# A change to a kernel

A Trainium2 kernel in Tile. Each change is traced through the code before it is run; then its result is given, and at the end why.

## The inputs

From the reference program:

~~~python
D_MODEL = 1024
BATCH = 1
SEQ = 1024
DEPTH = 1
DEC_BATCH = 1
DEC_SEQ = 1024
PAST_LEN = 128
N_META = 16
GRID_W = 64
HEAD_DIM = 64
N_Q_HEADS = 8
N_KV_HEADS = 2
ATTN_WIDTH = N_Q_HEADS * HEAD_DIM
KV_WIDTH = N_KV_HEADS * HEAD_DIM
LRU_WIDTH = D_MODEL - ATTN_WIDTH
LRU_BLOCKS = 8
LRU_BLOCK_W = LRU_WIDTH // LRU_BLOCKS
IN_WIDTH = ATTN_WIDTH + 2 * KV_WIDTH + 2 * LRU_WIDTH
CONV_W = 4
CONV_LEFT = 2
LRU_C = 8.0
ROPE_AXIS_DIM = HEAD_DIM // 2
ROPE_THETA = 10000.0
Q_BLOCK = 128
FFN_HIDDEN = -(-8 * D_MODEL // (3 * 256)) * 256
EPS = 1e-6
kernel_name = "hymba_griffin_axial_gqa_encoder"
_drawn_inputs = setup_inputs
def setup_inputs(seed: int = 0) -> dict:
    key = jax.random.key(seed)
    ks = jax.random.split(key, 24)
    f32 = jnp.float32
    nrm = lambda k, shape, scale: scale * jax.random.normal(k, shape, f32)
    gain = lambda k, shape: 1.0 + 0.02 * jax.random.normal(k, shape, f32)
    u = jax.random.uniform(ks[14], (DEPTH, 2, LRU_WIDTH), f32, minval=0.9, maxval=0.999)
    s = u ** (1.0 / LRU_C)
    lru_lam = jnp.log(s) - jnp.log1p(-s)
    return {
        "x_prompt": jax.random.normal(ks[0], (BATCH, SEQ, D_MODEL), f32),
        "x_sample": jax.random.normal(ks[1], (DEC_BATCH, DEC_SEQ, D_MODEL), f32),
        "meta_tokens": nrm(ks[2], (N_META, D_MODEL), 1.0),
        "norm_mix_g": gain(ks[3], (DEPTH, D_MODEL)),
        "w_in": nrm(ks[4], (DEPTH, D_MODEL, IN_WIDTH), D_MODEL ** -0.5),
        "q_norm_g": gain(ks[5], (DEPTH, HEAD_DIM)),
        "k_norm_g": gain(ks[6], (DEPTH, HEAD_DIM)),
        "conv_w": nrm(ks[7], (DEPTH, CONV_W, LRU_WIDTH), CONV_W ** -0.5),
        "conv_b": nrm(ks[8], (DEPTH, LRU_WIDTH), 0.01),
        "lru_w_a": nrm(ks[9], (DEPTH, 2, LRU_BLOCKS, LRU_BLOCK_W, LRU_BLOCK_W), LRU_BLOCK_W ** -0.5),
        "lru_b_a": nrm(ks[10], (DEPTH, 2, LRU_WIDTH), 0.01),
        "lru_w_x": nrm(ks[11], (DEPTH, 2, LRU_BLOCKS, LRU_BLOCK_W, LRU_BLOCK_W), LRU_BLOCK_W ** -0.5),
        "lru_b_x": nrm(ks[12], (DEPTH, 2, LRU_WIDTH), 0.01),
        "lru_lam": lru_lam,
        "attn_out_g": gain(ks[15], (DEPTH, ATTN_WIDTH)),
        "lru_out_g": gain(ks[16], (DEPTH, LRU_WIDTH)),
        "w_out": nrm(ks[17], (DEPTH, D_MODEL, D_MODEL), D_MODEL ** -0.5),
        "norm_ffn_g": gain(ks[18], (DEPTH, D_MODEL)),
        "w_gate_up": nrm(ks[19], (DEPTH, D_MODEL, 2 * FFN_HIDDEN), D_MODEL ** -0.5),
        "w_down": nrm(ks[20], (DEPTH, FFN_HIDDEN, D_MODEL), FFN_HIDDEN ** -0.5),
        "final_norm_g": gain(ks[21], (D_MODEL,)),
    }
def setup_inputs(seed=0):
    import zlib
    import numpy as np
    out = dict(_drawn_inputs(seed))
    spreads = {}
    factors = {'q_norm_g': 4.66,
     'k_norm_g': 4.675,
     'lru_b_a': 21.95,
     'lru_b_x': 8.0,
     'attn_out_g': 14.993,
     'lru_out_g': 15.025,
     'norm_ffn_g': 5.18,
     'final_norm_g': 7.489}
    for name, (base, spread) in spreads.items():
        noise = np.random.default_rng([zlib.crc32(name.encode()), seed]).standard_normal(out[name].shape)
        drawn = base * np.exp(spread * noise) if base else spread * noise
        out[name] = __import__('jax').numpy.asarray(drawn.astype(out[name].dtype))
    for name, factor in factors.items():
        out[name] = (out[name] * factor).astype(out[name].dtype)
    return out
~~~

## The kernel

This version passes the check below. Parts that the changes do not touch are left out, as marked.

~~~python
from contextlib import ExitStack
import concourse.bass as bass
import concourse.tile as tile
from concourse import mybir
from concourse._compat import with_exitstack
from concourse.masks import make_identity
F32 = mybir.dt.float32
F32R = mybir.dt.float32r
AF = mybir.ActivationFunctionType
ALU = mybir.AluOpType
AX = mybir.AxisListType
PSUM = bass.MemoryType.PSUM
P = 128
D = 1024
KD = D // P
NT = 1024
TT = NT // P
NM = 16
L = NT + NM
# ... lines 20 to 22 left out
LW = 512
CT = LW // P
# ... lines 25 to 34 left out
def cols(ap):
    n = 1
    for d in ap.shape[1:]:
        n *= d
    return n
class Engine:
# ... lines 41 to 48 left out
    def __init__(self, eng, kind, plan):
        self.eng, self.kind, self.plan, self.free, self.sqrt = eng, kind, plan, 0.0, False
        self.cold, self.win, self.busy = True, 0, 0.0
# ... lines 52 to 59 left out
    def __getattr__(self, op):
        fn = getattr(self.eng, op)
        def emit(*args, **kw):
            plan = self.plan
# ... lines 64 to 68 left out
            ins = [a for a in aps if not any(a is o for o in aps[:1])]
# ... lines 70 to 101 left out
class Plan:
    LEAD = 0.3
    def __init__(self):
        self.now = self.end = self.dma = 0.0
        self.depth = 0
        self.tasks = []
        self.tiles = {}
        self.slots = {}
        self.last = {}
        self.bufs = {"rope_sm": 1, "_sm_": 4, "_ps_g_": 5, "_ps_d_": 3}
    @staticmethod
    def key(ap):
        dims = list(ap.ap)
        lo = ap.offset % dims[0][0] if dims[0][0] else ap.offset
        hi = lo + 1
# ... lines 117 to 155 left out
    def done(self, ins, outs, end):
# ... lines 157 to 174 left out
    def spawn(self, g, wait=0.0):
        self.tasks.append([self.now + wait, g])
        return g
    def tick(self, us=0.0):
        self.now += us
        for e in list(self.tasks):
            if e[0] <= self.now + 1e-6:
                end, self.end = self.end, 0.0
                self.depth += 1
                try:
                    wait = next(e[1])
                    e[0] = max(self.now + 0.05, self.end - self.LEAD) if wait is None else self.now + wait
                except StopIteration:
                    self.tasks.remove(e)
                self.depth -= 1
                self.end = max(self.end, end)
    def live(self, *gs):
        return any(e[1] is g for e in self.tasks for g in gs)
    def wait_for(self, cond):
        while not cond():
            self.now = max(self.now, min(e[0] for e in self.tasks))
            self.tick()
    def finish(self, *gs):
        self.wait_for(lambda: not self.live(*gs))
# ... lines 199 to 202 left out
def hymba_kernel(ctx, tc, ins, outs, dbg=None):
    nc = tc.nc
    plan = Plan()
# ... lines 206 to 208 left out
    spawn, tick, live, wait_for, finish, drain = (
        plan.spawn, plan.tick, plan.live, plan.wait_for, plan.finish, plan.drain)
    sb = ctx.enter_context(tc.tile_pool(name="sb", bufs=1))
    ctx.enter_context(tc.manual_schedule())
    def slot(tag, shape, dt=F32, name=None):
        return sb.tile(shape, dt, tag=tag, name=name or tag)
    def fv(ap):
        return ap.bitcast(F32)
    def dump(name, ap):
        if dbg is not None and name in dbg:
# ... lines 219 to 226 left out
    sm = ctx.enter_context(tc.tile_pool(name="sm", bufs=4))
# ... lines 228 to 230 left out
    meta_lru = sb.tile([P, CT, NM], F32, name="meta_lru")
# ... lines 232 to 244 left out
    def setup_rope(T_, arena):
        T_.rope_k = False
        arena2 = slot(S_Z[2], [P, 1024], name="setup2")
        gq_b = arena[:, 0:HD]
        sync.dma_start(out=gq_b, in_=bcast_rows(ins["q_norm_g"][0]))
        sync.dma_start(out=gk_b, in_=bcast_rows(ins["k_norm_g"][0]))
        rc = arena2[:, 0:512].rearrange("p (t d) -> p t d", d=HD)
        rs = arena2[:, 512:1024].rearrange("p (t d) -> p t d", d=HD)
        sync.dma_start(out=rc, in_=ins["rope"][0].rearrange("(t p) d -> p t d", p=P))
        sync.dma_start(out=rs, in_=ins["rope"][1].rearrange("(t p) d -> p t d", p=P))
        yield 8.0
        for nm, g, scale in (("k", gk_b, 1.0), ("q", gq_b, 0.125)):
            T_.rope_k = nm == "q"
            if nm == "q":
                yield 30.0
            gs = arena[:, 128:192] if nm == "q" else arena[:, 192:256]
            pool.tensor_scalar(gs, g, scale, None, ALU.mult)
            pool.tensor_tensor(ropeC[nm], rc, gs[:, None, :].to_broadcast([P, TT, HD]), ALU.mult)
            yield
            gv = gs.rearrange("p (a b c) -> p a b c", a=2, b=2)
            for a in range(2):
                for b in range(2):
                    c0 = a * 32 + b * 16
                    pool.tensor_tensor(
                        ropeS[nm][:, :, c0:c0 + 16],
                        rs[:, :, c0:c0 + 16],
                        gv[:, a, 1 - b, :][:, None, :].to_broadcast([P, TT, 16]),
                        ALU.mult,
                    )
                yield
    def setup_lru(arena):
# ... lines 276 to 307 left out
    def rstd(src_ss, n, width, cols=1):
# ... lines 309 to 313 left out
    class WStream:
        def __init__(self, items, lo_eng, hi_dve=False):
            self.hi_dve = hi_dve
            self.items = items
            self.n_load = 0
            self.n_split = 0
            self.raw = {}
            self.out = {}
            self.lo_eng = lo_eng
        def load(self):
            i = self.n_load
            if i >= len(self.items):
                return
            self.n_load += 1
            raw = slot(f"wr{i % 2}", [P, 4, 256], name="wraw")
            for dst, src in self.items[i]:
                sync.dma_start(out=raw[:, :, dst], in_=src)
            self.raw[i] = raw
        def split(self, hi=None, lo=None):
            i = self.n_split
            if i >= len(self.items):
                return
            self.n_split += 1
            raw = self.raw.pop(i)
            hi = slot(f"wh{i % 2}", [P, 4, 256], F32R, name="whi") if hi is None else hi
            lo = slot(f"wl{i % 2}", [P, 4, 256], F32R, name="wlo") if lo is None else lo
            if self.hi_dve and 4 <= i < 10:
                dve.tensor_copy(hi, raw)
            else:
                act.copy(hi, raw)
            self.lo_eng(i).tensor_tensor(lo, raw, fv(hi), ALU.subtract)
            self.out[i] = (hi, lo)
        def prime(self, n_split=1):
            self.load()
            self.load()
            for _ in range(n_split):
                self.split()
        def take(self, i, ahead=True):
            if ahead:
                while self.n_split < min(i + 2, len(self.items)):
                    self.split()
                    self.load()
            return self.out.pop(i)
    def wcols(w, kh, c0, n):
        return w[kh * 512:(kh + 1) * 512, c0:c0 + n].rearrange("(k p) c -> p k c", p=P)
    def mm3(out, lh, ll, rh, rl, first, last):
        pe.matmul(out, lhsT=lh, rhs=rh, start=first, stop=False)
        pe.matmul(out, lhsT=lh, rhs=rl, start=False, stop=False)
        pe.matmul(out, lhsT=ll, rhs=rh, start=False, stop=last)
    def chain(*gs):
        for g in gs:
            yield from g
    S_Q = [f"s{i}" for i in range(4)]
    S_Z = [f"s{i}" for i in range(4, 8)]
    S_K, S_C, S_CH, S_CL, S_XIN, S_GW, S_GR = (f"s{i}" for i in range(10, 17))
    w_in = ins["w_in"][0]
    w_out = ins["w_out"][0]
    def norm_task(src, dst, g_b, n):
        ss = sm.tile([P, 1], F32, tag="ss", name="ss")
        act.activation(dst[:n], src[:n], AF.Square, accum_out=ss[:n])
        yield
        r = rstd(ss[:n], n, D)
        yield
        dve.scalar_tensor_tensor(dst[:n], src[:n], r[:n], g_b[:n], ALU.mult, ALU.mult)
    def trans_half(mk, xn, xs, c0, n, hf):
        tp = mk([P, 4, P], "tp")
        for i in range(4):
            k = hf * 4 + i
            pe.transpose(tp[:, i, :n], xn[:n, k * P:(k + 1) * P], idf[:n, :n])
        hi, lo = xs[hf][:, :, c0:c0 + n], xs[2 + hf][:, :, c0:c0 + n]
        act.copy(hi, tp[:, :, :n])
        dve.tensor_tensor(lo, tp[:, :, :n], fv(hi), ALU.subtract)
    class Trunk:
# ... lines 387 to 403 stand in the diff
        T.xt = {}
        T.xn = {}
    def xs_alloc(T, hf):
        for i, tag in enumerate((T.xa, T.xb)[hf]):
            T.xs[hf + 2 * i] = slot(tag, [P, 4, L], F32R, name="xs" + tag)
    XT_TAGS, XN_TAGS = [S_CH, S_CL] + S_Q[0:2], [S_XIN, S_GW] + S_Q[2:4]
    def xload(T, t):
        T.xt[t] = slot(XT_TAGS[t % 4], [P, D], name="xt")
        sync.dma_start(out=T.xt[t], in_=T.x[t * P:(t + 1) * P, :])
    def xnorm(T, t):
        T.xn[t] = slot(XN_TAGS[t % 4], [P, D], name="xn")
        yield from norm_task(T.xt.pop(t), T.xn[t], T.g, P)
        if t + 4 < TT:
            xload(T, t + 4)
    def xload_all(T, ts):
        for t in ts:
            if t in (4, 5):
                if t == 4:
                    T.xv = slot("V", [P, 2, D], name="xv")
                T.xn[t] = T.xv[:, t - 4]
            else:
                T.xn[t] = slot((S_CH, S_CL, "s2", "s3", None, None, S_XIN, S_GW)[t], [P, D], name="xn")
            sync.dma_start(out=T.xn[t], in_=T.x[t * P:(t + 1) * P, :])
    def xnorm_all(T, ts, mk):
        for t in ts:
            ss = sm.tile([P, 2], F32, tag="ssf", name="ssx")
            for hf in range(2):
                act.activation(mk([P, 512], "jk"), T.xn[t][:, hf * 512:hf * 512 + 512], AF.Square,
                               accum_out=ss[:, hf:hf + 1])
            yield
            pool.tensor_tensor(ss[:, 0:1], ss[:, 0:1], ss[:, 1:2], ALU.add)
            r = rstd(ss[:, 0:1], P, D)
            yield
            dve.scalar_tensor_tensor(T.xn[t], T.xn[t], r, T.g, ALU.mult, ALU.mult)
            yield
            T.xdone.add(t)
    def xtrans_all(T, hf, ts, mk, gap):
        for t in ts:
            while t not in T.xdone:
                yield
            trans_half(mk, T.xn[t], T.xs, NM + t * P, P, hf)
            yield gap
    def p1(T, b):
        T.st = ExitStack()
        ps = T.ps = T.st.enter_context(tc.tile_pool(name="ps", bufs=1, space=PSUM))
        st = ExitStack()
        ps_a = st.enter_context(tc.tile_pool(name="ps_a", bufs=1, space=PSUM))
# ... lines 451 to 459 stand in the diff
            return xs[k // 4][:, k % 4], xs[2 + k // 4][:, k % 4]
        ktok = slot(S_K, [P, TT, P], name="ktok")
        vst = slot("V", [P, TT, NKV, P], F32R, name="vst")
        qtok = []
        def norm_rope(ps, dst, C, S, nt, H, tmp, prev, done):
            n = nt * H * HD
            while live(*prev):
                yield
            xnn, sq = tmp(n)
            act.activation(sq.rearrange("p (t d) -> p t d", t=nt), ps, AF.Square)
            yield
            ss = sm.tile([P, nt * H], F32, tag=f"ssh{nt * H}", name="ssh")
# ... lines 472 to 474 left out
            r = rstd(ss, P, HD, nt * H)
            yield
            for t in range(nt):
                dve.tensor_tensor(
                    xnn[:, t * H * HD:(t + 1) * H * HD].rearrange("p (h d) -> p h d", d=HD),
                    ps[:, t, :].rearrange("p (h d) -> p h d", d=HD),
                    r[:, t * H:(t + 1) * H][:, :, None].to_broadcast([P, H, HD]), ALU.mult)
            done.append(1)
            while b == 0 and not T.rope_k:
                yield
            def swapped(eng, bb):
                for t in range(nt):
                    sl = slice(t * H * HD, (t + 1) * H * HD)
# ... lines 488 to 502 left out
        r_tasks, r_done, live_c = [], {}, {}
# ... lines 504 to 516 left out
        def q_ropes():
# ... lines 518 to 522 left out
            for qc, t in ((1, 0), (0, 2), (1, 2), (0, 4), (1, 4), (0, 6), (1, 6)):
                while (qc, t) not in r_done:
                    yield
                yield from q_rope(qc, t, rope_tmp(lambda: sm.tile([P, D], F32, tag="rope", name="ropet", bufs=1)))
                yield ROPE_GAP
        def kv_post(ps, t, nt, tmp, prev):
            vs = ps[:, :, 128:256].rearrange("p t (v d) -> p t v d", v=NKV)
            act.copy(vst[:, t:t + nt, :, 0:HD], vs)
            yield
            dve.tensor_tensor(vst[:, t:t + nt, :, HD:P], vs, fv(vst[:, t:t + nt, :, 0:HD]), ALU.subtract)
            yield from norm_rope(ps[:, :, 0:128], ktok[:, t:t + nt, :], ropeC["k"][:, t:t + nt, :],
                                 ropeS["k"][:, t:t + nt, :], nt, NKV, tmp, prev,
                                 r_done.setdefault(t, []))
        def kv_meta_post(kp):
            vs = kp[:, 128:256].rearrange("p (v d) -> p v d", v=NKV)
            act.copy(vmeta[:, :, 0:HD], vs)
            yield
            dve.tensor_tensor(vmeta[:, :, HD:P], vs, fv(vmeta[:, :, 0:HD]), ALU.subtract)
            tmp = slot(S_Q[3], [P, 512], name="ropem")[:NM, 0:256]
            act.copy(tmp[:, 128:256], kp[:, 0:128])
            act.activation(tmp[:, 0:128], tmp[:, 128:256], AF.Square)
            yield
            ss = sm.tile([P, NKV], F32, tag="ssh2", name="ssh")
            dve.tensor_reduce(ss[:NM], tmp[:, 0:128].rearrange("p (h d) -> p h d", d=HD), AX.X, ALU.add)
            yield
            r = rstd(ss[:NM], NM, HD, NKV)
            yield
            for v in range(NKV):
                dve.scalar_tensor_tensor(
                    kmeta[:, v * HD:(v + 1) * HD], tmp[:, 128 + v * HD:128 + (v + 1) * HD],
                    r[:NM, v:v + 1], gk_b[:NM], ALU.mult, ALU.mult)
        def conv_done(ct):
            wait_for(lambda: ct in live_c)
            finish(live_c[ct])
        def tok_half(ps, c0, n, wh, wl, hf, first, last):
            for k in range(4):
                xh, xl = xk(hf * 4 + k)
                mm3(ps, xh[:, c0:c0 + n], xl[:, c0:c0 + n], wh[:, k, :], wl[:, k, :],
                    first and k == 0, last and k == 3)
        def q_mm(qc, wbase, order, ready):
            banks = []
            for kh in range(2):
                wh, wl = ws.take(wbase + kh)
                for t in range(TT):
                    i = t // 2
                    if kh == 0 and t % 2 == 0:
                        ready(order[i])
                        banks.append(bank(order[i], [P, 2, 256], "qp"))
                    tok_half(banks[i][:, t % 2, :], NM + t * P, P, wh, wl, kh,
                             kh == 0 and t % 2 == 0, kh == 1 and t % 2 == 1)
                    if t % 2 == 1 and kh == 1:
                        if not qtok:
                            wait_for(lambda: CT - 1 in live_g)
                            qtok.extend(slot(S_Q[i], [P, 2, 512], name=f"qtok{i}") for i in range(4))
# ... lines 577 to 650 stand in the diff
            more = slot("s2", [P, 2, 512], name="ltr")
            B_["ltr"] = [arena[:, 3 * NB_ + 512 * i:3 * NB_ + 512 * (i + 1)] for i in range(3)] + [more[:, 0], more[:, 1]]
            gwr = B_["gwr"] = slot(S_GR, [P, 4, P], name="gwr")
            pool.memset(gwr, 0.0)
            B_["ch"] = slot(S_CH, [P, L], F32R, name="ch")
            B_["cl"] = slot(S_CL, [P, L], F32R, name="cl")
            B_["gwt"] = slot(S_GW, [P, 2, 4, P], F32R, name="gwt")
            gw_load(0)
        def gw_load(ct):
            for e in range(2):
                for i, nm in enumerate(("lru_w_a", "lru_w_x")):
                    sync.dma_start(
                        out=B_["gwr"][e * 64:(e + 1) * 64, 2 * i:2 * i + 2, e * 64:(e + 1) * 64],
                        in_=ins[nm][0, :, 2 * ct + e].rearrange("d i j -> i d j"))
        def gate_task(ct, d, c0, c1):
            arena, la, lv, lw, ltr, ch, cl, gwt = (B_[k] for k in ("arena", "la", "lv", "lw", "ltr", "ch", "cl", "gwt"))
            n = c1 - c0
            o = c0 if d == 0 else NT + c0
            if n == NM:
                tr = arena[:, 8192 - NM:]
            else:
                tr = ltr[cnt[0] % (5 if ct < CT - 1 else 3)]
# ... lines 673 to 678 stand in the diff
                act.activation(dst, gp[:, :n], AF.Tanh, scale=0.5, bias=hb[:, d, ct:ct + 1])
            yield
            act.activation(a, tr, AF.Exp, scale=c2[:, d, ct:ct + 1], bias=c2[:, d, ct:ct + 1])
            act.activation(tr, tr, AF.Tanh, scale=c2n[:, d, ct:ct + 1], bias=c2n[:, d, ct:ct + 1])
            dve.scalar_tensor_tensor(v, v, 1.0, css[ct % 2][:, c0:c1], ALU.add, ALU.mult)
            yield
            pool.tensor_tensor(w_, a, a, ALU.mult)
            yield
            dve.scalar_tensor_tensor(w_, w_, 1.0, tr, ALU.add, ALU.mult)
        def conv_task(ct):
            xin, cs = xins[ct % 2], css[ct % 2]
            dve.tensor_scalar(cs, xin[:, 0:L], convw[:, ct, 0:1], convb[:, ct:ct + 1], ALU.mult, ALU.add)
            dve.scalar_tensor_tensor(cs, xin[:, 1:1 + L], convw[:, ct, 1:2], cs, ALU.mult, ALU.add)
            yield
            dve.scalar_tensor_tensor(cs, xin[:, 2:2 + L], convw[:, ct, 2:3], cs, ALU.mult, ALU.add)
            dve.scalar_tensor_tensor(cs, xin[:, 3:3 + L], convw[:, ct, 3:4], cs, ALU.mult, ALU.add)
            yield
        sf, sr = slice(0, L), slice(L, NB_)
        live_f, live_r, live_g, live_z = {}, {}, {}, {}
        def lru_task(ct):
# ... lines 699 to 708 stand in the diff
            la, lv, lw, ch, cl, gwt, gwr = (B_[k] for k in ("la", "lv", "lw", "ch", "cl", "gwt", "gwr"))
# ... lines 710 to 716 stand in the diff
            dve.tensor_tensor(cl, cs, fv(ch), ALU.subtract)
            yield
            live_g[ct] = []
            for i, (d, c0, c1) in enumerate([(0, 0, NM), (0, NM, NM + 512), (0, NM + 512, L),
                                             (1, NM + 512, L), (1, NM, NM + 512)]):
                if ct and i == 0:
                    while ct - 1 not in live_f or live(live_f[ct - 1]):
                        yield
                if ct and i == 3:
                    while ct - 1 not in live_r or live(live_r[ct - 1]):
                        yield
                while ct == CT - 1 and i > 3 and live(live_g[ct][i - 3]):
                    yield
                live_g[ct].append(spawn(gate_task(ct, d, c0, c1)))
                if i:
# ... lines 732 to 741 stand in the diff
                mul.tensor_tensor(lv[:, sf], lv[:, sf], lw[:, sf], ALU.mult)
                yield
                dve.tensor_tensor_scan(lv[:, 0:NM], la[:, 0:NM], lv[:, 0:NM], 0.0, ALU.mult, ALU.add)
                yield
                dve.tensor_tensor_scan(rec, la[:, NM:L], lv[:, NM:L], lv[:, NM - 1:NM], ALU.mult, ALU.add)
            def rev():
                yield
                mul.tensor_tensor(lv[:, sr], lv[:, sr], lw[:, sr], ALU.mult)
# ... lines 750 to 753 left out
                (pool if ct < CT - 1 else dve).tensor_tensor(rec, rec, lv[:, sr], ALU.add)
            live_f[ct] = spawn(fwd())
            live_r[ct] = spawn(rev())
            yield
            while live(live_f[ct], live_r[ct], *live_z[ct]):
                yield
            yield
            dve.scalar_tensor_tensor(z[ct], z[ct], 0.25, rec, ALU.mult, ALU.mult)
        def gelu_task(ct, o, r0):
            t = z[ct][:, r0:r0 + 512]
            act.activation(t, o, AF.Square, scale=GELU_A ** 0.5)
            yield
            dve.scalar_tensor_tensor(t, t, 1.0, o, ALU.add, ALU.mult)
            yield
            act.activation(t, t, AF.Tanh, scale=GELU_S)
# ... lines 769 to 808 stand in the diff
            zw = T.zw = [slot(t, [P, CT, NT], F32R, name="zw") for t in T.xa]
            zs = T.zs = slot("wl0", [P, NT], name="zs")
            zq = slot("wh0", [P, NT], name="zq")
            for ct in range(CT):
                while live(lru_tasks[ct]):
                    yield
                act.mul(zw[0][:, ct], z[ct], g_lru[:, ct:ct + 1])
                act.activation(zs if ct == 0 else zq, z[ct], AF.Square)
                yield
                dve.scalar_tensor_tensor(zw[1][:, ct], z[ct], g_lru[:, ct:ct + 1], fv(zw[0][:, ct]),
                                         ALU.mult, ALU.subtract)
                if ct:
                    dve.tensor_tensor(zs, zs, zq, ALU.add)
                T.n_z = ct + 1
                yield
        def h_task():
            while live(T.k_task, *lru_tasks):
                yield
            T.h = slot("H", [P, TT, D], name="h")
# ... lines 828 to 834 stand in the diff
            tps = []
            for c0 in (0, 512, 1024):
                tp = bank(f"a{c0 // 512}", [P, 512], "ktp")
                tps.append(tp)
                if c0 < NT:
                    for i in range(4):
                        pe.transpose(tp[:, i * P:(i + 1) * P], ktok[:, c0 // P + i, :], idf)
                else:
                    pe.transpose(tp[:, :NM], kmeta, idf[:NM, :NM])
            yield
            parts = []
            for i, tp in enumerate(tps):
                cc = slice(i * 512, min(i * 512 + 512, L))
                n = cc.stop - cc.start
                for v in range(NKV):
                    same = slice(v * HD, (v + 1) * HD)
                    act.copy(kh_[v][same, cc], tp[same, :n])
                    parts.append((v, same, slice((1 - v) * HD, (2 - v) * HD), cc, tp[same, :n]))
            for v, same, other, cc, src in parts:
# ... lines 854 to 869 stand in the diff
            pass
        T.q1 = q_mm(1, 12, ("d1", "t0", "t1", "d0"), ready)
        for kh, t in T.q1:
            if t == 0:
                T.k_task = spawn(k_prep())
                spawn(h_task())
            if t == TT - 1:
                break
        T.z_task = spawn(z_task())
        finish(T.k_task)
        st.close()
        T.r_done = r_done
        T.vst, T.qtok = vst, qtok
    def attention(T, b):
        vst, qtok, kh_, kl_ = T.vst, T.qtok, T.kh, T.kl
        bank, bank_t = T.bank, T.bank_t
        T.tset = (0, 1)
        S = T.st.enter_context(tc.tile_pool(name="ps_s", bufs=1, space=PSUM)).tile([P, 3, 512], F32, name="S")
        dve.memset(S[:, 2, 346:348], NEG)
        def out_block(aw, wt, t, c0, n, r, tmp=None):
            op = bank("d1", [P, 512], "op")[:, :n]
            cs_ = slice(c0, c0 + n)
            for ct in range(CT):
                a_h, a_l = aw(ct)
                w_h, w_l = wt(ct)
                mm3(op, a_h, a_l, w_h, w_l, ct == 0, ct == CT - 1)
                if ct < CT - 1 and (n == 512 or ct == 1):
                    yield
            if tmp is None:
                dve.scalar_tensor_tensor(T.h[:, t, cs_], op, r, T.h[:, t, cs_], ALU.mult, ALU.add)
            else:
                act.mul(tmp[:, c0 // 512], op, r)
# ... lines 902 to 908 left out
        def wl_split(ck, raw):
            hi = slot(("wh1", "s7")[ck % 2], [P, CT, 256], F32R, name="wLh")
            lo = slot(("wl1", "wl0")[ck % 2], [P, CT, 256], F32R, name="wLl")
# ... lines 912 to 916 left out
        def out_l():
# ... lines 918 to 932 left out
            for ck in range(4):
# ... lines 934 to 936 left out
                hi, lo = wl_t[ck]
# ... lines 938 to 951 left out
        T.l_done = False
# ... lines 953 to 969 left out
        def qs_prep(qb, pr):
            wait_for(lambda: len(T.r_done.get((pr // 2, qb * 2), "")) > 2)
# ... lines 972 to 1007 left out
        def p_trans(j, part):
            u = (j // 2) % 2
            pt = p_t[j][0]
            cols = slice((j % 2) * P, (j % 2 + 1) * P)
# ... lines 1012 to 1016 left out
            hi, lo = pt_b[u][:, 0, ks, cols], pt_b[u][:, 1, ks, cols]
# ... lines 1018 to 1076 left out
        T.n_pv = T.a_begun = T.a_done = T.n_x2 = T.n_sub = 0
# ... lines 1078 to 1093 left out
            g2 = sm.tile([P, D], F32, tag="rope", name="gffn", bufs=1)
# ... lines 1095 to 1145 left out
        for _ in pvs:
# ... lines 1147 to 1149 left out
        for _ in range(2):
            next(filler)
        T.ffn_begin()
        xs = T.x2s = [slot(t, [P, 4, NT], F32R, name="x2" + t) for t in T.xb]
        early = []
        for _ in filler:
# ... lines 1156 to 1160 left out
        T.n_early = len(early)
        dump(f"h1{b}", T.h)
        T.st.close()
    def ffn(T, b, nxt):
# ... lines 1165 to 1167 left out
        ps_g = st.enter_context(tc.tile_pool(name="ps_g", bufs=5, space=PSUM))
        ps_d = st.enter_context(tc.tile_pool(name="ps_d", bufs=3, space=PSUM))
        ws = T.ws2
        x2a = [slot(t, [P, 4, NT], F32R, name="x2" + t) for t in T.xa]
        xs = [T.x2s[0], x2a[0], T.x2s[1], x2a[1]]
        def x2t(hf, ts):
            for t in ts:
                wait_for(lambda: T.n_x2 > t)
                trans_half(lambda sh, nm: ps_d.tile(sh, F32, tag="d", name=nm), T.x2[t], xs, t * P, P, hf)
# ... lines 1177 to 1179 left out
        def wd_load(t):
            raw = slot((S_CH, S_CL)[t % 2], [P, D], name="wdraw")
            sync.dma_start(out=raw, in_=ins["w_down"][0, t * P:(t + 1) * P, :])
            if t % 3 == 1:
                both = slot("V", [P, 2, D], F32R, name="wdv")
                hi, lo = both[:, 0], both[:, 1]
            else:
                a_, b_ = ("s6", "s7") if t % 3 == 0 else (S_K, S_C)
                hi = slot(a_, [P, D], F32R, name="wdh")
                lo = slot(b_, [P, D], F32R, name="wdl")
# ... lines 1190 to 1192 left out
        def gu(t, side=iter(()), begin=lambda kh: None):
            accs = [ps_g.tile([P, 512], F32, tag="g", name="gu") for _ in range(4)]
            ah = slot(f"s{2 * (t % 3)}", [P, NT], F32R, name="acth")
            al = slot(f"s{2 * (t % 3) + 1}", [P, NT], F32R, name="actl")
            for kh in range(2):
                wh, wl = ws.take(2 * t + kh)
                begin(kh)
                for i in range(4):
                    w0 = (i % 2) * P
                    c0 = (i // 2) * 512
                    for k in range(4):
                        kk = kh * 4 + k
# ... lines 1205 to 1217 left out
        def down(ts, tmps=None):
            for t in range(TT):
                for hf in range(2):
                    op = ps_d.tile([P, 512], F32, tag="d", name="dn")
                    cs_ = slice(hf * 512, hf * 512 + 512)
                    for i, ht in enumerate(ts):
                        ah, al = act_t[ht]
                        wh, wl = wd_t[ht]
# ... lines 1226 to 1229 left out
                    else:
                        tmp = tmps[:, t % 2]
# ... lines 1232 to 1246 left out
        for _ in x2t(0, range(T.n_early, 4)):
            pass
        side = chain(x2t(0, range(4, 8)), x2t(1, range(8)))
        for _ in range(2):
# ... lines 1251 to 1291 left out
        if nxt is not None:
# ... lines 1293 to 1297 left out
            def rest():
                spawn(xnorm_all(nxt, (6, 7), mk_g), 3.0)
                while live(nxt.tr):
                    yield
                yield from xtrans_all(nxt, 1, (0, 2, 3, 4, 5, 1), mk_g, 0.8)
                for hf in range(2):
                    yield from xtrans_all(nxt, hf, (6, 7), mk_g, 0.8)
# ... lines 1305 to 1320 left out
    def ffn_stream(T):
        wgu = ins["w_gate_up"][0]
        items = []
# ... lines 1324 to 1329 left out
        T.ws2 = WStream(items, lambda i: pool if i % 2 else dve)
# ... lines 1331 to 1334 left out
    for T in trunks:
        T.ffn_begin = lambda T=T: ffn_stream(T)
    T = trunks[0]
# ... lines 1338 to 1345 left out
    T.nx = []
# ... lines 1347 to 1367 left out
def build(inputs, dbg_shapes=None):
# ... lines 1369 to 1371 left out
    arrays, ins = {}, {}
# ... lines 1373 to 1375 left out
        return nc.dram_tensor(name, a.shape, mybir.dt.from_np(a.dtype), kind="ExternalInput").ap()
    xs = [put("in_x_prompt", inputs["x_prompt"]), put("in_x_sample", inputs["x_sample"])]
    ins["x"] = [a[0] for a in xs]
    for n in _INS:
        ins[n] = put("in_" + n, inputs[n])
    ins["rope"] = put("in_rope", rope_tables())
    outs = [nc.dram_tensor(f"out_{i}", (1, NT, D), F32, kind="ExternalOutput").ap()[0] for i in range(2)]
# ... lines 1383 to 1391 left out
~~~

## The check

Each version is built for the chip and then run in the instruction-level simulator with its race detector on. The run must end, and the outputs must be finite and agree with the reference within bounds. A version can fail by a data race, a semaphore race, a deadlock, NaN or inf, wrong values, a read of memory that it has not written, or a refusal by the build. The simulator fills memory that was never written with NaN and refuses most reads of bytes that still belong to an earlier tile. Tile gives a tile its slot at its first write; tiles of one tag take their slots in the order in which the code first writes them, while other ready work may be reordered; a deadlock over slots is found when the kernel is built. The race detector takes semaphore waits and drains, with what follows from them, as order. Queue order serves between TensorE's matmuls and transposes, except in the row-tile case below; on another engine it does not order a compute instruction's write after an earlier compute instruction's read, whatever the distance. It also counts as data races, when nothing orders them, two engines on one PSUM bank and 32-partition quadrant, reads included; two matmuls from different row tiles of one tiling mode into one bank and quadrant; and two Pool instructions in which different Q7 cores both read or both write the same 16 partitions, the cores being counted from each operand's start partition. A wait on an engine's compute instruction covers its earlier compute instructions. Most reads of SBUF or PSUM bytes last written under another tensor's name are refused, padding included.

## Change 1, to the kernel above

~~~diff
--- before.py
+++ after.py
@@ -387,17 +387,19 @@
         pass
     def p1_begin(T, b):
         T.x = ins["x"][b]
-        items = [[(slice(0, 256), wcols(w_in, kh, 512, 256))] for kh in range(2)]
+        kv = [[(slice(0, 256), wcols(w_in, kh, 512, 256))] for kh in range(2)]
+        items = []
         for ct in range(CT):
             for kh in range(2):
                 items.append([
                     (slice(0, 128), wcols(w_in, kh, 768 + ct * P, P)),
                     (slice(128, 256), wcols(w_in, kh, 1280 + ct * P, P)),
                 ])
+        items[2 * b:2 * b] = kv
         for c0 in (0, 256):
             for kh in range(2):
                 items.append([(slice(0, 256), wcols(w_in, kh, c0, 256))])
-        T.ws = WStream(items, lambda i: pool if 4 <= i else dve, True)
+        T.ws = WStream(items, lambda i: pool if i >= (4 if b else 2) else dve, True)
         T.xa, T.xb = (("XH0", "XL0"), ("XH1", "XL1"))[::1 if b == 0 else -1]
         T.xs = [None] * 4
         T.g = sm.tile([P, D], F32, tag="rope", name="gmix", bufs=1)
@@ -451,9 +453,15 @@
         T.tset, T.ti = (0, 1, 2), 0
         def bank(tag, shape, name):
             return (ps_a if tag[0] == "a" else ps).tile(shape, F32, tag=tag, name=name)
+        last_t = {}
         def bank_t(shape, name):
             T.ti += 1
-            return bank(f"t{T.tset[T.ti % len(T.tset)]}", shape, name)
+            i = T.tset[T.ti % len(T.tset)]
+            last_t[i] = bank(f"t{i}", shape, name)
+            return last_t[i]
+        def next_t():
+            t = last_t.get(T.tset[(T.ti + 1) % len(T.tset)])
+            return 0.0 if t is None else plan.last.get(t.name, 0.0) - plan.now
         T.bank, T.bank_t = bank, bank_t
         ws, xs = T.ws, T.xs
         def xk(k):
@@ -577,74 +585,20 @@
                         spawn(q_post(banks[i], t - 1, qc))
                     tick()
                     yield kh, t
-        w0, w1 = ws.take(0, False), ws.take(1, False)
-        def xm_task():
-            xm = slot(S_C, [P, D], name="xm")
-            xmn = slot("H", [P, D], name="xmn")
-            sync.dma_start(out=xm[:NM], in_=ins["meta_tokens"])
-            yield 6.0
-            yield from norm_task(xm, xmn, T.g, NM)
-            yield
-            for hf in range(2):
-                trans_half(bank_t, xmn, xs, 0, NM, hf)
-        if b == 0:
-            for hf in range(2):
-                xs_alloc(T, hf)
-            nx = T.nx
-            xm = spawn(xm_task(), 16.0)
-            setup = slot(S_Z[3], [P, 1024], name="setup")
-            rp, lr = spawn(setup_rope(T, setup)), spawn(setup_lru(setup), 20.0)
-        def early_splits():
-            ws.split(slot(S_CH, [P, 4, 256], F32R, name="w2h"), slot(S_CL, [P, 4, 256], F32R, name="w2l"))
-            ws.load()
-            yield
-            if b == 0:
-                while live(xm):
-                    yield
-                w3 = slot("H", [P, 2, 4, 256], F32R, name="w3")
-                ws.split(w3[:, 0], w3[:, 1])
-            else:
-                ws.split(slot("s6", [P, 4, 256], F32R, name="w3h"), slot("s7", [P, 4, 256], F32R, name="w3l"))
-            ws.load()
-        for t in range(TT + 1):
-            if t == 6:
-                early = spawn(early_splits())
-            if b == 0 and t + 2 < TT:
-                nx.append(spawn(xnorm(T, t + 2)))
-            if b == 0 and t < TT:
-                finish(nx[t])
-            if t > 2:
-                wait_for(lambda: t < 5 or r_done.get(t - 5))
-            if t:
-                kp = bank(("a2", "a1", "d0", "d1")[t % 4], [P, 1, 256], "qp0")
-            for hf in range(2):
-                if b == 0 and t < TT:
-                    trans_half(bank_t, T.xn[t], xs, NM + t * P, P, hf)
-                tick()
-                if t:
-                    tok_half(kp[:, 0], NM + (t - 1) * P, P, *(w0, w1)[hf], hf, hf == 0, hf == 1)
-                tick()
-            if t:
-                if t % 4 == 1:
-                    ktmp = slot(S_Z[t // 4], [P, 4, 2, P], name="kropet")
-                r_tasks.append(spawn(kv_post(kp, t - 1, 1, lambda n, r=ktmp[:, (t - 1) % 4]: (r[:, 0], r[:, 1]), [])))
-        if b == 0:
-            finish(xm)
-            mp = bank("t0", [NM, 256], "mp")
-            for kh in range(2):
-                tok_half(mp, 0, NM, *(w0, w1)[kh], kh, kh == 0, kh == 1)
-            r_tasks.append(spawn(kv_meta_post(mp)))
-        r0_tasks = list(r_tasks)
-        finish(early)
+        r0_tasks = []
         z = {}
         NB_ = L + NT
         B_ = {}
-        xins = [slot(t, [P, L + 4], name="xin") for t in ("s0", S_XIN)]
-        for xin in xins:
-            pool.memset(xin[:, 0:2], 0.0)
-            pool.memset(xin[:, L + 2:L + 3], 0.0)
-        css = [slot(t, [P, L], name="c") for t in ("s1", S_C)]
+        xins, css = [], []
         cnt = [0]
+        def xin_of(ct):
+            if ct == len(xins) and ct < 2:
+                xin = slot(("s0", S_XIN)[ct], [P, L + 4], name="xin")
+                pool.memset(xin[:, 0:2], 0.0)
+                pool.memset(xin[:, L + 2:L + 3], 0.0)
+                xins.append(xin)
+                css.append(slot(("s1", S_C)[ct], [P, L], name="c"))
+            return xins[ct % 2]
         def lru_buffers():
             arena = B_["arena"] = slot("H", [P, 8192], name="arena")
             B_["la"], B_["lv"], B_["lw"] = (arena[:, i * NB_:(i + 1) * NB_] for i in range(3))
@@ -673,6 +627,8 @@
                 cnt[0] += 1
             a, v, w_ = la[:, o:o + n], lv[:, o:o + n], lw[:, o:o + n]
             for i, (dst, hb) in enumerate(((tr, hb_a), (v, hb_x))):
+                while next_t() > 0.1:
+                    yield next_t()
                 gp = bank_t([P, 512], "gp")
                 m = 2 * i + d
                 mm3(gp[:, :n], gwt[:, 0, m, :], gwt[:, 1, m, :], ch[:, c0:c1], cl[:, c0:c1], True, True)
@@ -699,10 +655,10 @@
             while b == 0 and live(lr):
                 yield
             live_c[ct] = spawn(conv_task(ct))
-            while live(live_c[ct]) or (ct and (ct - 1 not in live_g or live(*live_g[ct - 1]))):
+            while live(live_c[ct]) or T.n_g < ct:
                 yield
             if ct == 0:
-                while lru_mm.done < 1 or b == 1 and live(T.after):
+                while T.n_mm < 1 or b == 1 and live(T.after):
                     yield
                 lru_buffers()
                 yield 2.5
@@ -710,7 +666,7 @@
             cs = css[ct % 2]
             dve.tensor_copy(gwt[:, 0], gwr)
             yield
-            pool.tensor_tensor(gwt[:, 1], gwr, fv(gwt[:, 0]), ALU.subtract)
+            dve.tensor_tensor(gwt[:, 1], gwr, fv(gwt[:, 0]), ALU.subtract)
             if ct + 1 < CT:
                 gw_load(ct + 1)
             dve.tensor_copy(ch, cs)
@@ -732,10 +688,13 @@
                     yield
             while live(*live_g[ct]):
                 yield
+            T.n_g = ct + 1
             yield
             for sg in (sf, sr):
                 act.activation(lw[:, sg], lw[:, sg], AF.Sqrt)
             yield
+            while ct == 0 and (T.n_kv == 0 or live(*r0_tasks)):
+                yield
             rec = sm.tile([P, NT], F32, tag="rope", name="rec", bufs=1)
             mul = pool if ct < CT - 1 else dve
             def fwd():
@@ -769,40 +728,146 @@
             yield
             dve.scalar_tensor_tensor(t, t, 1.0, o, ALU.add, ALU.mult)
         lin_chunks = [(0, 348), (348, 694), (694, L)] if b == 0 else [(NM, NM + 512), (NM + 512, L)]
-        def lru_mm(ct, wbase):
-            pin = [bank(f"a{i}", [P, 512], "pin") for i in range(len(lin_chunks))]
-            pg = [bank(f"d{i}", [P, 512], "pg") for i in range(2)]
-            accs = [(pin[i][:, :c1 - c0], 0, c0, c1) for i, (c0, c1) in enumerate(lin_chunks)]
-            accs += [(pg[i], 128, NM + 512 * i, NM + 512 * (i + 1)) for i in range(2)]
+        NPIN = len(lin_chunks)
+        lru_tasks = []
+        T.n_g = T.n_mm = T.n_kv = 0
+        class LruMM:
+            def __init__(self, ct, w):
+                self.ct, self.w = ct, w
+                self.o = {}
+            def cols(self, ai):
+                return lin_chunks[ai] if ai < NPIN else (NM + 512 * (ai - NPIN), NM + 512 * (ai - NPIN + 1))
+            def piece(self, ai, kh, evac=True):
+                ct, lin = self.ct, ai < NPIN
+                c0, c1 = self.cols(ai)
+                if kh == 0:
+                    self.o[ai] = bank(f"a{ai}" if lin else f"d{ai - NPIN}", [P, 512], "pin" if lin else "pg")
+                o = self.o[ai][:, :c1 - c0]
+                wh, wl = self.w[kh]
+                ws_ = slice(0, P) if lin else slice(P, 2 * P)
+                for k in range(4):
+                    xh, xl = xk(kh * 4 + k)
+                    mm3(o, wh[:, k, ws_], wl[:, k, ws_], xh[:, c0:c1], xl[:, c0:c1], kh == 0 and k == 0, kh == 1 and k == 3)
+                    if k == 1:
+                        tick()
+                if kh == 1 and evac:
+                    self.evac(ai)
+                tick()
+            def evac(self, ai):
+                ct, lin, o = self.ct, ai < NPIN, self.o[ai]
+                c0, c1 = self.cols(ai)
+                o = o[:, :c1 - c0]
+                if ct > 1:
+                    conv_done(ct - 2)
+                if lin:
+                    xin = xin_of(ct)
+                    act.copy(xin[:, 2 + c0:2 + c1], o)
+                    if ai == 0:
+                        if b == 0:
+                            pool.tensor_copy(meta_lru[:, ct, :], xin[:, 2:2 + NM])
+                        else:
+                            pool.tensor_copy(xin[:, 2:2 + NM], meta_lru[:, ct, :])
+                    if c1 == L:
+                        lru_tasks.append(spawn(lru_task(ct)))
+                else:
+                    if ct not in z:
+                        finish(*r0_tasks)
+                        z[ct] = slot(S_Z[ct], [P, NT], name=f"z{ct}")
+                    live_z.setdefault(ct, []).append(spawn(gelu_task(ct, o, c0 - NM)))
+            def both(self, ai):
+                for kh in range(2):
+                    self.piece(ai, kh, False)
+            def rest(self, pins=range(NPIN)):
+                for ais in (pins, range(NPIN, NPIN + 2)):
+                    for kh in range(2):
+                        for ai in ais:
+                            self.piece(ai, kh)
+                        if kh == 0 and ais is not pins:
+                            ws.split()
+                            ws.load()
+                ws.split()
+                ws.load()
+                T.n_mm = self.ct + 1
+        first = ws.take(0, False), ws.take(1, False)
+        def xm_task():
+            xm = slot(S_C, [P, D], name="xm")
+            sync.dma_start(out=xm[:NM], in_=ins["meta_tokens"])
+            yield 6.0
+            yield from norm_task(xm, wx[:, 4], T.g, NM)
+            yield
+            for hf in range(2):
+                trans_half(bank_t, wx[:, 4], xs, 0, NM, hf)
+        def split_task(bufs):
+            for hi, lo in bufs:
+                ws.split(hi, lo)
+                ws.load()
+                yield
+        def kv_mm(t, tag, w, tmp):
+            kp = bank(tag, [P, 1, 256], "qp0")
+            for hf in range(2):
+                tok_half(kp[:, 0], NM + t * P, P, *w[hf], hf, hf == 0, hf == 1)
+                tick()
+                yield
+            r_tasks.append(spawn(kv_post(kp, t, 1, lambda n: (tmp[:, 0], tmp[:, 1]), [])))
+        if b == 0:
+            for hf in range(2):
+                xs_alloc(T, hf)
+            wx = slot("H", [P, 5, D], name="wx")
+            wxr = wx[:, 0:4].bitcast(F32R).rearrange("p i (k c) -> p i k c", k=4)
+            second = (wxr[:, 0], wxr[:, 1]), (wxr[:, 2], wxr[:, 3])
+            xm = spawn(xm_task(), 9.0)
+            early = spawn(split_task(second), 12.0)
+            setup = slot(S_Z[3], [P, 1024], name="setup")
+            rp, lr = spawn(setup_rope(T, setup)), spawn(setup_lru(setup), 20.0)
+            nx = T.nx
+            for t in range(TT + 1):
+                if t + 2 < TT:
+                    nx.append(spawn(xnorm(T, t + 2)))
+                if t < TT:
+                    finish(nx[t])
+                if t > 3:
+                    wait_for(lambda: r_done.get(t - 4))
+                if t % 4 == 1:
+                    ktmp = slot(S_Z[t // 4], [P, 4, 2, P], name="kropet")
+                kv = kv_mm(t - 1, ("a2", "d0", "d1")[t % 3], first, ktmp[:, (t - 1) % 4]) if t else iter(())
+                for hf in range(2):
+                    if t < TT:
+                        trans_half(bank_t, T.xn[t], xs, NM + t * P, P, hf)
+                    tick()
+                    next(kv, None)
+                next(kv, None)
+                if t == 4:
+                    finish(early, xm)
+                    mm0 = LruMM(0, second)
+                    mm0.both(0)
+                elif t == 7:
+                    mm0.both(1)
+            mm0.both(2)
+            for ai in range(NPIN):
+                mm0.evac(ai)
+            mp = bank("t0", [NM, 256], "mp")
             for kh in range(2):
-                wh, wl = ws.take(wbase + kh)
-                for ai, (o, w0, c0, c1) in enumerate(accs):
-                    for k in range(4):
-                        kk = kh * 4 + k
-                        xh, xl = xk(kk)
-                        mm3(o, wh[:, k, w0:w0 + P], wl[:, k, w0:w0 + P], xh[:, c0:c1], xl[:, c0:c1],
-                            kk == 0, kk == KD - 1)
-                        if k == 1:
-                            tick()
-                    if kh == 1:
-                        if ct > 1:
-                            conv_done(ct - 2)
-                        xin = xins[ct % 2]
-                        if w0 == 0:
-                            act.copy(xin[:, 2 + c0:2 + c1], o)
-                            if ai == 0:
-                                if b == 0:
-                                    pool.tensor_copy(meta_lru[:, ct, :], xin[:, 2:2 + NM])
-                                else:
-                                    pool.tensor_copy(xin[:, 2:2 + NM], meta_lru[:, ct, :])
-                            if c1 == L:
-                                lru_tasks.append(spawn(lru_task(ct)))
-                        else:
-                            if ct not in z:
-                                finish(*r0_tasks)
-                                z[ct] = slot(S_Z[ct], [P, NT], name=f"z{ct}")
-                            live_z.setdefault(ct, []).append(spawn(gelu_task(ct, o, c0 - NM)))
-                    tick()
+                tok_half(mp, 0, NM, *first[kh], kh, kh == 0, kh == 1)
+            r_tasks.append(spawn(kv_meta_post(mp)))
+        else:
+            second = [tuple(slot(tag, [P, 4, 256], F32R, name="wkv") for tag in tags)
+                      for tags in (("s6", "s7"), ("s3", "s5"))]
+            early = spawn(split_task(second))
+            mm0 = LruMM(0, first)
+        mm0.rest(() if b == 0 else range(NPIN))
+        if b == 1:
+            finish(early)
+            for t in range(TT):
+                if t > 3:
+                    wait_for(lambda: r_done.get(t - 4))
+                if t % 4 == 0:
+                    ktmp = sm.tile([P, 4, 2, P], F32, tag="rope", name="kropet", bufs=1)
+                for _ in kv_mm(t, ("a2", "a0", "a1", "d0")[t % 4], second, ktmp[:, t % 4]):
+                    pass
+        r0_tasks = list(r_tasks)
+        T.n_kv = TT
+        for ct in range(1, CT):
+            LruMM(ct, (ws.take(2 + 2 * ct, False), ws.take(3 + 2 * ct, False))).rest()
         def z_task():
             while live(T.k_task):
                 yield
@@ -828,7 +893,7 @@
             for t in range(TT):
                 sync.dma_start(out=T.h[:, t, :], in_=T.x[t * P:(t + 1) * P, :])
         def k_prep():
-            while CT - 1 not in live_g or live(*live_g[CT - 1]):
+            while T.n_g < CT:
                 yield
             T.kh = kh_ = [slot(t, [P, L], F32R, name="kh") for t in (S_C, S_CH)]
             T.kl = kl_ = [slot(t, [P, L], F32R, name="kl") for t in (S_CL, S_GW)]
@@ -854,16 +919,11 @@
                 dve.tensor_tensor(kl_[v][same, cc], src, fv(kh_[v][same, cc]), ALU.subtract)
                 sync.dma_start(out=fv(kh_[v][other, cc]), in_=fv(kh_[v][same, cc]))
                 sync.dma_start(out=fv(kl_[v][other, cc]), in_=fv(kl_[v][same, cc]))
-        lru_tasks = []
-        lru_mm.done = 0
-        for ct in range(CT):
-            lru_mm(ct, 2 + 2 * ct)
-            lru_mm.done = ct + 1
         T.n_z = 0
         T.ropes = spawn(q_ropes())
         def ready(o):
             if o[0] == "t":
-                wait_for(lambda: CT - 1 in live_g and not live(*live_g[CT - 1]))
+                wait_for(lambda: T.n_g == CT)
             if o[0] == "d":
                 finish(*live_z[CT - 1][int(o[1]):int(o[1]) + 1])
         for _ in q_mm(0, 10, ("a0", "a1", "d0", "a2"), ready):
~~~

### Trace

1. Hunks in order.
- `p1_begin`: the `kv` items go to index `2*b`; `lo_eng` switches to pool at 2 (b=0) or 4 (b=1).
- `bank_t` records `last_t`; `next_t` reads `plan.last`.
- The old prologue is removed; `xin_of` allocates `xins` and `css` lazily on s0, S_XIN, s1, S_C.
- `gate_task` yields on `next_t()`.
- `lru_task` waits on `T.n_g`, `T.n_mm`; `gwt[:, 1]` moves to dve; `rec` (tag "rope") waits for `r0_tasks`.
- `LruMM` replaces `lru_mm`; new prologues: `wx` in "H" (b=0); `wkv` in s6, s7, s3, s5 and `ktmp` in "rope" (b=1).
- `k_prep` and `ready` use `T.n_g`.

2. Weight indices. b=0: items 0,1 kv; 2,3 ct0; 4,5 ct1; 8,9 ct3; 10–13 q. b=1: 0,1 ct0; 2,3 kv; the rest alike. `first` and `second` are used accordingly, and `take(2 + 2 * ct)` gives 4, 6, 8. `take(i, False)` pops `out[i]`, so the splits must be ahead. After `split_task`, `n_split` is 4; `mm0.rest` splits 4 and 5; ct1 splits 6,7; ct2 8,9; ct3 10,11. `take(10)` looks ahead to min(12,14)=12, already reached. Indices agree.

3. Does a split overwrite wh/wl still to be read? Split 4 (wh0) comes after the pg kh=0 pieces; every kh=0 piece has been traced by then. Split 5 (wh1) comes after all kh=1 pieces. For b=0, `first` was last read by `mp`, traced before `rest`. The slot release orders the overwrite.

4. b=1: is `early` done before `rest` splits item 4? If not, the direct `ws.split()` would take item 3 into the wh slots. `early` is spawned with wait 0; every `tick()` in a piece steps it once `now` reaches `end - LEAD`. Four pin pieces and two pg pieces, 12 matmuls times two per tick, precede the first direct split. The time model in `emit` is left out; two steps over twelve ticks fit as printed.

5. PSUM tags, b=0. Trip t writes `kp` for token t-1 in ("a2","d0","d1")[t % 3]: t=1 d0, t=2 d1, t=3 a2, t=4 d0. At t=4, `wait_for(r_done.get(0))` means the last reads of token 0's bank are traced (`done.append(1)` follows the `ps` multiplies). t=8 waits token 4 (trip 5, d1) and takes d1. `both(0)` takes a0 at t=4, `both(1)` a1 at t=7, neither in the rotation. Then `both(2)` takes a2, last held by trip 6 (token 5), and `rest` takes d0 (token 6) and d1 (token 7), with no `r_done` wait. The old code had only `finish(xm)` and `finish(early)` there, and its last tiles sat in d1, a2 with a similar gap. Token 5's task has had two trips of ticks. Token 7's task is spawned after trip 8; before d1's first write come `both(2)`, `mp` and the d0 piece, with six ticks. Reads traced later stay attached to the old tile, so the new matmul waits for its release. Those reads run on ACT and DVE and need nothing from later PE work. The evacs queued on ACT need a0–a2 only. No cycle is visible.

6. Are the columns ready? `both(0)` reads xs columns 0:348, meta and tokens 0–2 (16+384=400); `finish(early, xm)` precedes it. `both(1)` at t=7 reads 348:694, `both(2)` to 1040; token 7 is transposed at t=7. Each accumulation has start at kh=0,k=0 and stop at kh=1,k=3 in its own bank.

7. `wx` in "H". Shape [P,5,1024] fp32, 20 KiB, below the 32 KiB arena. `wx[:, 4]` is written by `norm_task` on [:16] and read on [:16]. `wxr` is a float32r view of a tile declared F32; `act.copy(hi, raw)` writes F32R, `fv(hi)` reads it back, all under the name wx. k=4 gives c=256, matching `wh[:, k, ws_]`. Writers and matmul readers use the same dtype. Whether the builder accepts an F32R view of an F32 tile, the Trainium skill does not say. For i=2,3 `lo_eng` is pool; operands are SBUF, legal. `act.copy` to hi and DVE writes to `wx[:, 4]` touch disjoint bytes.

8. "H" hand-over. `lru_buffers` allocates arena after `T.n_mm < 1` clears, and `T.n_mm = 1` is set after the last pg piece that reads `second`. Arena's first write follows every wx read in trace order.

9. Lazy `xin`. At b=0 `xin_of(0)` runs after the loop; s0 held `xt` for t%4==2, long consumed. `css[0]` on s1 is first written by conv. S_C: `xm` then `css[1]`. S_XIN held `xn[4]`, consumed at t=4. Padding 0:2 and L+2 is memset; conv reads up to column L+2. Columns 2:18 come from the evac (b=0) or `meta_lru` (b=1), in the same branch as before.

10. b=0 `z[0]`. At the first pg evac `r0_tasks` is still `[]`, so `finish(*r0_tasks)` waits for nothing. `z[0]` takes S_Z[0]=s4, the `ktmp` of tokens 0–3, first written by the gelu Square. Have those tasks ended? They stall on `T.rope_k`, set about 8 µs after `setup_rope` starts, well before trip 8. A late Pool or DVE read could only deadlock if it queued behind something needing `z[0]`; tokens 0–3 ended trips earlier. `ktmp` at t=5 is `S_Z[5 // 4]`=s5, released to `z[1]` after `r0_tasks` is filled. `z[2]`, `z[3]` (arena2, setup) have the same timing as before.

11. b=1 tags. `z[0]` takes s4 and `wkv` avoids it (s6, s7, s3, s5). s3 held `xn[3]`; its last transposes belong to the previous `rest()`, and whether they end before `p1` starts sits in lines left out. `z[1]` on s5 comes after the kv matmuls. `ropem` on s3 is b=0 only. `more` on s2 does not clash.

12. b=1 "rope" tag, bufs=1: `T.g`, `ktmp`(0–3), `ktmp`(4–7), `rec`. At t=4 only `r_done[0]` is awaited, so tasks 1–3 may still use the first `ktmp`. The second one's first write is token 4's Square on ACT, which waits for the release. Token 3's Square was queued earlier; its remaining uses are on DVE and Pool and, after the reduce, depend on `rstd`, whose lines are left out. If `rstd` has an ACT step, token 3's must precede token 4's Square; token 3 was spawned 24 matmuls earlier. DVE order is the tighter point: token 4's V subtract needs no `ktmp`, while its reduce waits on the Square, and token 3's rope operations must be queued ahead of that reduce. One token's matmul time separates them; this depends on the planner's timing. `rec` waits for `T.n_kv` and `r0_tasks`, so it comes after both.

13. b=1 banks: t=0 a2 (free, NPIN=2), a0, a1 evacuated, d0 held by `gelu_task` reads, which need only `z[0]`. `gate_task`: `yield next_t()` yields a positive wait and the loop ends as `now` advances. `T.n_g` is set after the gates end, replacing the same condition. The dve subtract for `gwt[:, 1]` follows a same-engine copy, which Tile tracks.

14. Weighing. No fault is certain on the printed lines. The riskiest new access is the second b=1 `ktmp` on the single "rope" slot with only `r_done.get(t - 4)` awaited, a possible slot deadlock; `rec` is closed by `while ct == 0 and (T.n_kv == 0 or live(*r0_tasks))`. Next comes the F32R view of `wx`. The forecast is a pass by a narrow margin, deadlock being the likeliest failure.

Verdict before the run: it passes the check (chance of passing: 52 in 100).

### Result

The version deadlocked.

~~~text
DeadlockException: Deadlock detected!
Tile kropet_11335 (needed by I-11380, InstActivation from kernel.py::100) is waiting for a slot of tag 'rope' of pool 'sm' (bufs=1); all of that tag's slots are held by kropet_11162.
Tile wraw_11696 (needed by I-11697, InstDMACopy from kernel.py::77) is waiting for a slot of tag 'wr0' of pool 'sb' (bufs=1); all of that tag's slots are held by wraw_11112.
Tile gp_11447 (needed by I-11448, InstMatmult from kernel.py::100) is waiting for a slot of tag 't1' of pool 'ps' (bufs=1); all of that tag's slots are held by gp_11432.
If the tiles on a line above must be live at the same time, raise bufs= for their tag or give some of them another tag.
  line 1449, in kernel: nc, arrays = build(inputs)
  line 1444, in build: with tile.TileContext(nc) as tc:
~~~

## Trying a fix

Step 12 named this wait: `kropet_11335`, tokens 4-7, needs `rope`, held by `kropet_11162`, tokens 0-3, whose rope work may be queued behind gate operations. `finish(*r_tasks)` must precede reuse. Banks a0, a1, d0 carry the same slip into ct 1, so `r_done` is awaited.

~~~diff
--- before.py
+++ after.py
@@ -862,7 +862,9 @@
                     wait_for(lambda: r_done.get(t - 4))
                 if t % 4 == 0:
+                    finish(*r_tasks)
                     ktmp = sm.tile([P, 4, 2, P], F32, tag="rope", name="kropet", bufs=1)
                 for _ in kv_mm(t, ("a2", "a0", "a1", "d0")[t % 4], second, ktmp[:, t % 4]):
                     pass
+            wait_for(lambda: all(r_done.get(t) for t in range(TT)))
         r0_tasks = list(r_tasks)
         T.n_kv = TT
~~~

All accesses to the first `kropet` are now traced before the second one's Square, so none can queue behind it. The second wait puts the last reads of a0, a1 and d0 ahead of the next matmuls. The waited tasks depend on no later weight work, and no tile is added. The other two waits in the message look like followers on ACT. A later fault in the second trunk may have been hidden, since the timing of left-out lines is unknown. Chance of passing: 69 in 100.

The patched version was refused by the build.

~~~text
DOES NOT COMPILE: [INTERNAL_ERROR] [NCC_INLA001] Unhandled exception with message: === BIR verification failed ===
Reason: Instruction output is consumed by FP32r matmult I-464 but is not rounded to FP32r
Instruction: I-352
Opcode: Activation
Instruction Source: (Activation: I-352)Source Kernel "build:"File "kernel.py",line 100
Output index: 0
Argument AP:
Access Pattern: [[5120,16],[1,1024]]
Offset: 4096
Memory Location: {wx_149}@SB<0,156096>(128x20480)#Internal DebugInfo: <wx_149||[128, 5, 1024]>
[cut]
~~~

### A second try, on top of the first

The first patch did what it set out to do: the slot deadlock is gone, and a fault it hid now shows. The build refuses I-352, an Activation writing `[[5120,16],[1,1024]]` at offset 4096 of `wx_149`: 16 partitions of `wx[:, 4]`, the plain F32 Square of `norm_task`. It counts as consumed by the FP32r matmul I-464. The weight parts of `wx` end at 4 * 1024 = 4096, so no byte is shared; the check likely goes by memory location, and the message is cut below. The change set this off by packing `xmn` beside the weights. The repair must separate the tiles: `wx` holds four F32R parts only, and `xmn` goes to s5, `S_Z[1]`, which `ktmp` takes only at t=5, after `finish(early, xm)`. The b=1 `wkv` tiles are already F32R alone.

~~~diff
--- before.py
+++ after.py
@@ -794,8 +794,9 @@
             sync.dma_start(out=xm[:NM], in_=ins["meta_tokens"])
             yield 6.0
-            yield from norm_task(xm, wx[:, 4], T.g, NM)
+            xmn = slot(S_Z[1], [P, D], name="xmn")
+            yield from norm_task(xm, xmn, T.g, NM)
             yield
             for hf in range(2):
-                trans_half(bank_t, wx[:, 4], xs, 0, NM, hf)
+                trans_half(bank_t, xmn, xs, 0, NM, hf)
         def split_task(bufs):
             for hi, lo in bufs:
@@ -813,7 +814,6 @@
             for hf in range(2):
                 xs_alloc(T, hf)
-            wx = slot("H", [P, 5, D], name="wx")
-            wxr = wx[:, 0:4].bitcast(F32R).rearrange("p i (k c) -> p i k c", k=4)
-            second = (wxr[:, 0], wxr[:, 1]), (wxr[:, 2], wxr[:, 3])
+            wx = slot("H", [P, 4, 4, 256], F32R, name="wx")
+            second = (wx[:, 0], wx[:, 1]), (wx[:, 2], wx[:, 3])
             xm = spawn(xm_task(), 9.0)
             early = spawn(split_task(second), 12.0)
~~~

Every engine write to `wx` is now F32R, and the meta row has a location that only transposes read. `xmn` needs 4 KiB per partition, the size `ktmp` already gives s5, while `wx` shrinks to 16 KiB inside the 32 KiB of "H". The new risk is another early user of s5 in the left-out setup lines. Beyond that, the simulator and race detector have not yet spoken on this version, so a third fault may still be hidden. Chance of passing: 77 in 100.

The patched version passed the check.

The patched version passed, though it was not run on a chip. The patch cures both faults. It gives up `wx[:, 4]` beside the weights and, at b=1, the freedom to trace token 4's matmuls before tokens 0–3's rope work; a wait inside `kv_mm` before its spawn should keep more, but was not run. The wait on `r_done` for a0, a1 and d0 was never run alone, so its need is unproven, as is the "same slip" claimed for those banks. The first try's "followers on ACT" does not fit the `wr0` wait directly: a weight item from 4 to 9 is split by `dve.tensor_copy` and, at b=1, by a Pool subtract, so that slot is released by DVE and Pool reads.

## Why change 1 failed

The rule that decides: a tile gets its slot at its first write, as the check says, and Tile releases a bufs=1 slot only after every access of its holder. Here `tc.manual_schedule()` keeps each engine's instructions in the order in which the code writes them, so a late access cannot pass a stopped instruction. The message names the slot and its holder; which access of the first `kropet` was late it does not print, and the lines of the rope work are partly left out, so the path through the queues is inferred. The earlier kernel used separate tags through `S_Z[t // 4]`.

The second rule comes from the build: an Activation's write to a tile that an FP32r matmul reads must be rounded to FP32r, even where its bytes are disjoint from those the matmul reads. The earlier kernel kept the plain `xmn` and the F32R `w3` in separate tiles. The build produces no program in either case.

On a chip. The build stops while the instructions are being ordered, so no program exists and nothing reaches a chip.

The trace in hindsight. Step 12 reached the right tile and the right instruction, then left it open: "One token's matmul time separates them; this depends on the planner's timing." Step 14 turned that into a pass, citing a line that closes `rec` and none that closes `ktmp`.

The printed code gave no such guarantee. `kv_mm` has two `tick()` calls per token, each `tick` steps a task at most once, and `kv_post` with `norm_rope` shows at least three yields before `done.append(1)`, with the rope work after it. Step 12 also missed that token 0's rope work follows its own flag, and that `gate_task` shares the ACT and DVE queues.

Step 4's "12 matmuls times two per tick" should read six matmuls per tick, twelve ticks. Step 10's "about 8 µs" is too early: `T.rope_k` becomes true only at the "q" pass, after `yield 8.0` and the three yields of the "k" pass with their Pool work.

Step 7 suspected `wx` for its view. The refusal named the plain F32 write to `wx[:, 4]` instead, although, as that step says, its bytes are disjoint from the weights. "Writers and matmul readers use the same dtype" holds for the four weight parts, not for the whole tile. In the patched version both the view and the shared tile are gone, so no run tested the view by itself.

To carry over. When a change puts successive scratch tiles on one bufs=1 tag while spawned tasks still use the earlier tile, check that a wait, or the order of the code, puts the last use by every such task ahead of the new tile's first write and of all that waits for it. A flag set midway through one task does not show this. When a change packs plain F32 data beside F32R matmul operands in one tile, give each its own tile; disjoint bytes did not satisfy the build here.
